# Packing the five score levels of the HGRN2 scan into 64-column strips of two PSUM banks, with one PE wait per block

A Trainium2 kernel in raw Bass, reviewed for correctness before it was run.

## The reference

~~~python
import math
import jax, jax.numpy as jnp
from jax import lax
import numpy as np
D_MODEL = 1024
BATCH = 1
SEQ = 2048
DEPTH = 1
D_MIX = D_MODEL
HG_HEADS = 4
HG_DK = 128
HG_DV = 128
HG_WIDTH = HG_HEADS * HG_DV
HG_CHUNK = 64
AT_HEADS = 8
AT_HEAD_DIM = 64
AT_WIDTH = AT_HEADS * AT_HEAD_DIM
DILATED_PATTERNS = ((128, 1), (512, 4), (2048, 16))
ATT_BLOCK = 128
ROPE_THETA = 10000.0
NORM_EPS = 1e-6
IN_SPLITS = (HG_HEADS * HG_DK, HG_HEADS * HG_DK, HG_WIDTH, HG_WIDTH,
             AT_WIDTH, AT_WIDTH, AT_WIDTH, AT_WIDTH)
IN_COLS = sum(IN_SPLITS)
kernel_name = "hgrn2_dilated_attn_parallel_hybrid"
def rms_norm(x, w):
    xf = x.astype(jnp.float32)
    y = xf * lax.rsqrt(jnp.mean(xf * xf, axis=-1, keepdims=True) + NORM_EPS)
    return y * w.astype(jnp.float32)
def rope(x, positions):
    half = x.shape[-1] // 2
    inv_freq = 1.0 / (ROPE_THETA ** (jnp.arange(half, dtype=jnp.float32) / half))
    ang = positions.astype(jnp.float32)[:, None] * inv_freq[None, :]
    cos = jnp.cos(ang)[:, None, :]
    sin = jnp.sin(ang)[:, None, :]
    x1, x2 = x[..., :half], x[..., half:]
    return jnp.concatenate([x1 * cos - x2 * sin, x2 * cos + x1 * sin], axis=-1)
def hgrn2_mixer(q, f_logit, i, lb):
    B, S, H, DK = q.shape
    DV = i.shape[-1]
    C = HG_CHUNK
    nC = S // C
    log_f = jnp.logaddexp(jnp.log(lb), jnp.log1p(-lb) + jax.nn.log_sigmoid(f_logit))
    k = -jnp.expm1(log_f)
    q = jax.nn.silu(q)
    def chunks(t):
        return t.reshape(B, nC, C, H, t.shape[-1]).transpose(1, 0, 3, 2, 4)
    causal = (jnp.arange(C)[:, None] >= jnp.arange(C)[None, :])[:, :, None]
    def step(state, inp):
        qc, kc, vc, gc = inp
        b = jnp.cumsum(gc, axis=2)
        o_inter = jnp.einsum('bhck,bhkv->bhcv', qc * jnp.exp(b), state)
        diff = b[:, :, :, None, :] - b[:, :, None, :, :]
        decay = jnp.exp(jnp.where(causal, diff, -jnp.inf))
        scores = jnp.einsum('bhtk,bhtsk,bhsk->bhts', qc, decay, kc)
        o_intra = jnp.einsum('bhts,bhsv->bhtv', scores, vc)
        b_last = b[:, :, -1:, :]
        k_dec = kc * jnp.exp(b_last - b)
        new_state = jnp.exp(b_last[:, :, 0, :])[..., None] * state + \
            jnp.einsum('bhsk,bhsv->bhkv', k_dec, vc)
        return new_state, o_inter + o_intra
    state0 = jnp.zeros((B, H, DK, DV), jnp.float32)
    _, out = lax.scan(step, state0, (chunks(q), chunks(k), chunks(i), chunks(log_f)))
    return out.transpose(1, 0, 3, 2, 4).reshape(B, S, H, DV)
def dilated_window_attention(q, k, v, window, dilation):
    B, S, H, Dh = q.shape
    span = window // dilation
    assert span <= ATT_BLOCK
    BLK = ATT_BLOCK
    L = S // dilation
    nb = -(-L // BLK)
    Lp = nb * BLK
    def to_sub(t):
        t = t.reshape(B, L, dilation, H, Dh).transpose(0, 2, 3, 1, 4)
        return jnp.pad(t, ((0, 0), (0, 0), (0, 0), (0, Lp - L), (0, 0)))
    def band(t):
        tp = jnp.pad(t, ((0, 0), (0, 0), (0, 0), (BLK, 0), (0, 0)))
        tp = tp.reshape(B, dilation, H, nb + 1, BLK, Dh)
        return jnp.concatenate([tp[:, :, :, :-1], tp[:, :, :, 1:]], axis=-2)
    qb = to_sub(q).reshape(B, dilation, H, nb, BLK, Dh)
    kb = band(to_sub(k))
    vb = band(to_sub(v))
    s = jnp.einsum('bdhnqc,bdhnkc->bdhnqk', qb, kb) * (Dh ** -0.5)
    qi = jnp.arange(BLK)[:, None]
    kj = jnp.arange(2 * BLK)[None, :]
    dist = qi + BLK - kj
    key_idx = jnp.arange(nb)[:, None, None] * BLK + kj[None] - BLK
    valid = (dist >= 0)[None] & (dist <= span)[None] & (key_idx >= 0)
    s = jnp.where(valid, s, -jnp.inf)
    m = jnp.max(s, axis=-1, keepdims=True)
    p = jnp.exp(s - m)
    l = jnp.sum(p, axis=-1, keepdims=True)
    o = jnp.einsum('bdhnqk,bdhnkc->bdhnqc', p, vb) / l
    lse = (m + jnp.log(l))[..., 0]
    o = o.reshape(B, dilation, H, Lp, Dh)[:, :, :, :L].transpose(0, 3, 1, 2, 4).reshape(B, S, H, Dh)
    lse = lse.reshape(B, dilation, H, Lp)[..., :L].transpose(0, 3, 1, 2).reshape(B, S, H)
    return o, lse
def setup_inputs(seed: int = 0) -> dict:
    key = jax.random.key(seed)
    ks = jax.random.split(key, 8)
    x = jax.random.normal(ks[0], (BATCH, SEQ, D_MODEL), jnp.float32)
    norm_w = 1.0 + 0.02 * jax.random.normal(ks[1], (DEPTH, D_MODEL), jnp.float32)
    w_in = jax.random.normal(ks[2], (DEPTH, D_MODEL, IN_COLS), jnp.float32) * D_MODEL ** -0.5
    hgrn_lb_logits = 0.5 * jax.random.normal(ks[3], (DEPTH + 1, HG_HEADS * HG_DK), jnp.float32)
    hg_norm_w = 1.0 + 0.02 * jax.random.normal(ks[4], (DEPTH, HG_HEADS * HG_DV), jnp.float32)
    w_out = jax.random.normal(ks[5], (DEPTH, D_MIX, D_MODEL), jnp.float32) * D_MIX ** -0.5
    final_norm_w = 1.0 + 0.02 * jax.random.normal(ks[6], (D_MODEL,), jnp.float32)
    return {"x": x, "norm_w": norm_w, "w_in": w_in, "hgrn_lb_logits": hgrn_lb_logits,
            "hg_norm_w": hg_norm_w, "w_out": w_out, "final_norm_w": final_norm_w}
def reference(x, norm_w, w_in, hgrn_lb_logits, hg_norm_w, w_out, final_norm_w):
    B, S, _ = x.shape
    positions = jnp.arange(S, dtype=jnp.int32)
    lb_table = jnp.cumsum(jax.nn.softmax(hgrn_lb_logits.astype(jnp.float32), axis=0), axis=0)
    split_points = list(np.cumsum(IN_SPLITS)[:-1])
    h = x
    for layer in range(DEPTH):
        u = rms_norm(h, norm_w[layer])
        proj = jnp.einsum('bsd,dc->bsc', u, w_in[layer].astype(jnp.float32))
        hg_q, hg_f, hg_i, hg_z, at_q, at_k, at_v, at_z = jnp.split(proj, split_points, axis=-1)
        lb = jnp.clip(lb_table[layer], 1e-6, 1.0 - 1e-6).reshape(HG_HEADS, HG_DK)
        o_hg = hgrn2_mixer(hg_q.reshape(B, S, HG_HEADS, HG_DK),
                           hg_f.reshape(B, S, HG_HEADS, HG_DK),
                           hg_i.reshape(B, S, HG_HEADS, HG_DV), lb)
        g = hg_norm_w[layer].astype(jnp.float32).reshape(HG_HEADS, HG_DV)
        o_hg = o_hg * lax.rsqrt(jnp.mean(o_hg * o_hg, axis=-1, keepdims=True) + NORM_EPS) * g
        o_hg = o_hg.reshape(B, S, HG_WIDTH) * jax.nn.silu(hg_z)
        q = rope(at_q.reshape(B, S, AT_HEADS, AT_HEAD_DIM), positions)
        k = rope(at_k.reshape(B, S, AT_HEADS, AT_HEAD_DIM), positions)
        v = at_v.reshape(B, S, AT_HEADS, AT_HEAD_DIM)
        outs, lses = [], []
        for window, dilation in DILATED_PATTERNS:
            o_i, lse_i = dilated_window_attention(q, k, v, window, dilation)
            outs.append(o_i)
            lses.append(lse_i)
        mix_w = jax.nn.softmax(jnp.stack(lses, axis=0), axis=0)[..., None]
        o_at = jnp.sum(mix_w * jnp.stack(outs, axis=0), axis=0)
        o_at = o_at.reshape(B, S, AT_WIDTH) * jax.nn.silu(at_z)
        mixed = jnp.concatenate([o_hg, o_at], axis=-1)
        y = jnp.einsum('bsc,cd->bsd', mixed, w_out[layer].astype(jnp.float32))
        h = h + y.astype(h.dtype)
    return rms_norm(h, final_norm_w).astype(x.dtype)
_drawn_inputs = setup_inputs
def setup_inputs(seed=0):
    import zlib
    import numpy as np
    out = dict(_drawn_inputs(seed))
    spreads = {}
    factors = {'norm_w': 4.613, 'hgrn_lb_logits': 2.71, 'hg_norm_w': 7.514, 'final_norm_w': 2.738}
    for name, (base, spread) in spreads.items():
        noise = np.random.default_rng([zlib.crc32(name.encode()), seed]).standard_normal(out[name].shape)
        drawn = base * np.exp(spread * noise) if base else spread * noise
        out[name] = __import__('jax').numpy.asarray(drawn.astype(out[name].dtype))
    for name, factor in factors.items():
        out[name] = (out[name] * factor).astype(out[name].dtype)
    return out
~~~

## The kernel before

This version passed the check below.

Parts that the change does not touch are left out, as marked.

~~~python
import itertools
from contextlib import ExitStack
import numpy as np
import concourse.bass as bass
from concourse import mybir
F32 = mybir.dt.float32
F32R = mybir.dt.float32r
I32 = mybir.dt.int32
ALU = mybir.AluOpType
ACT = mybir.ActivationFunctionType
P = 128
SEQ, D = 2048, 1024
KT_N = D // P
TILES = SEQ // P
HG_UNITS, AT_UNITS = 4, 4
DENSE = HG_UNITS
AT_BLOCKS = AT_UNITS * 4
AT_TILES = AT_UNITS * 16
HG_PIECES = 4 * (2 * HG_UNITS + 3)
GC = 256
PIECES = 4
X_SLOTS = 4
Q_SLOTS = 3
NEAR_SLOTS = 3
FAR_SLOTS = 6
AT_SLOTS = 3
MX_SLOTS = 4
BLOCKS = 4
BT = SEQ // BLOCKS
CH = BT // P
HD = 64
EPS = 1e-6
PARTS = 8
LEVELS = 5
MASKED = -1e30
ONE = 1
HG_BLOCKS = HG_UNITS * BLOCKS
HG_TILES = ((3, 3, 3, 3), (4, 4, 4, 4), (4, 4, 4, 4), (2, 3, 6, 5))
SPLIT_AT = (1, 4, 7, 10)
def hg_steps():
    steps = [("N", 0, 0), ("G", 0, 0), ("G", 0, 1), ("P", 0, 0)] + [("V", 0, i) for i in range(2)]
    steps += [("G", 0, 2), ("G", 0, 3), ("K", 0, 0), ("L", 0, 0), ("P", 0, 1)]
    steps += [("V", 0, 2), ("V", 0, 3)] + [("T", 0, t) for t in range(4)]
    for n in range(HG_BLOCKS):
        u, b = divmod(n, BLOCKS)
        tile = sum(HG_TILES[u][:b]) + (4 if u == 0 else 0)
        tiles = [("T", u, tile + i) for i in range(HG_TILES[u][b])]
        steps.append(("M", u, b))
        if n + 1 < HG_BLOCKS:
            steps += [("K", *divmod(n + 1, BLOCKS)), ("L", *divmod(n + 1, BLOCKS))]
        if b == 0 and u > 0:
            steps += [("V", u, 2), ("V", u, 3)]
        if n + 2 < HG_BLOCKS:
            steps.append(("P", *divmod(n + 2, BLOCKS)))
        else:
            steps += tiles[:2]
# ... lines 57 to 70 left out
HG_STEPS = hg_steps()
# ... lines 72 to 89 left out
def far_runs(tile):
    runs, kk, many = [], 0, tile // CH % BLOCKS + 1
    while kk < many:
        run = min(many - kk, FAR_SLOTS - far_slot(tile, kk) % FAR_SLOTS)
        runs.append((kk, run))
        kk += run
    return runs
def far_loads(tile):
    return sum(len(far_runs(z)) for z in range(tile % 2, tile + 1, 2))
def build(nc, x, w_groups, w_units, w_out, norm_w, gate_g, lb_logits, final_w, rope, near_mask, far_mask, tri_masks, out):
    vg_dram = nc.dram_tensor("values_gates", (HG_UNITS, SEQ, GC), F32, kind="Internal").ap()
    v_dram = nc.dram_tensor("values", (2, SEQ, GC), F32, kind="Internal").ap()
    mixed_dram = nc.dram_tensor("mixed", (SEQ, D // 2), F32, kind="Internal").ap()
    at_dram = nc.dram_tensor("attended", (D // 2, SEQ), F32, kind="Internal").ap()
    wt_dram = nc.dram_tensor("mix_weights", (AT_BLOCKS, 2, 2, BT), F32, kind="Internal").ap()
    stat_dram = nc.dram_tensor("far_stats", (AT_BLOCKS, BT * 4), F32, kind="Internal").ap()
    with ExitStack() as ctx:
        BASE = 1152
        def at(name, start, shape, dt=F32):
            return nc.alloc_sbuf_tensor_at(name, [P] + list(shape), dt, offset=BASE + 4 * start)
        def sem(name):
            return ctx.enter_context(nc.semaphore(name))
        bank = [ctx.enter_context(nc.psum_tensor(f"bank{i}", [P, 512], F32)) for i in range(8)]
        U_HI, U_LO, W_AT, STAGE, IDENT, SG, VG, ROOM_AT, NW = 0, 16384, 32768, 40960, 41984, 42112, 42368, 42880, 57040
        ROOM = NW - ROOM_AT
# ... lines 115 to 138 left out
        r = Room()
        tri = r.take(3 * P).bitcast(I32).rearrange("p (m t) -> p m t", m=3)
        lb_all, omlb_all = r.take(HG_UNITS), r.take(HG_UNITS)
        lb, omlb = r.take(1), r.take(1)
# ... lines 143 to 149 left out
        q_in = r.take(BT)
        st = r.take(CH, P)
        k_tok = r.take(CH, P)
        states = [r.take(CH, P) for _ in range(2)]
# ... lines 154 to 196 left out
        w16, _ = take("w16", [2, 2, CH])
        u_raw = at("u_raw", U_LO, [KT_N, SEQ])
        wo_hi = [u_hi[:, :, 512 * s:512 * s + 512] for s in range(2)]
        wo_lo = [u_lo[:, :, 512 * s:512 * s + 512] for s in range(2)]
        wo_raw = [u_raw[:, :, 512 * s:512 * s + 512] for s in range(2)]
        strips = iter([U + SEQ * k + D + 512 * z for U in (U_HI, U_LO) for k in range(KT_N) for z in range(2)])
        def late(name, shape, dt=F32):
            where = [next(strips) for _ in range(int(np.prod(shape)) // 512)]
            assert where[-1] - where[0] < D
            return at(name, where[0], shape, dt)
        mT_hi = [late(f"mT_hi{s}", [KT_N, P], F32R) for s in range(2)]
        mT_lo = [late(f"mT_lo{s}", [KT_N, P], F32R) for s in range(2)]
        xr = [late(f"xr{s}", [D]) for s in range(MX_SLOTS)]
        hh = [late(f"hh{s}", [D]) for s in range(2)]
        hsq, fw = late("hsq", [D]), late("fw", [D])
        at_in = [late(f"at_in{s}", [4, P]) for s in range(AT_SLOTS)]
        mx = [late(f"mx{s}", [D // 2]) for s in range(MX_SLOTS)]
        last_gate = late("last_gate", [BT])
        ms_f, rs_f, o_half = at("ms_f", STAGE, [TILES]), at("rs_f", STAGE + TILES, [TILES]), at("o_half", STAGE + 2 * TILES, [1])
        def gate_of(n):
            return last_gate[:, :] if n == AT_BLOCKS - 1 else gate[:, :]
        def y_bank(t, half):
            return ((bank[0], bank[7]) if t == 0 or t % 2 else (bank[3], bank[6]))[half]
        def turn_bank(t):
            return (bank[0], bank[7])[t] if t < 2 else bank[1 + t % 2]
        const_ready, tri_landed, lb_landed = sem("const_ready"), sem("tri_landed"), sem("lb_landed")
        lb_step, lb_ready, g_landed = sem("lb_step"), sem("lb_ready"), sem("g_landed")
        x_landed0, x_landed1, xsq_done = sem("x_landed0"), sem("x_landed1"), sem("xsq_done")
        rstd_done, xn_done, xT_done = sem("rstd_done"), sem("xn_done"), sem("xT_done")
        un_done, uhi_done, ulo_done = sem("un_done"), sem("uhi_done"), sem("ulo_done")
        w_landed0, w_landed1, hi_done = sem("w_landed0"), sem("w_landed1"), sem("hi_done")
        lo_done, vz_ready, sig_done = sem("lo_done"), sem("vz_ready"), sem("sig_done")
        gate_done, gated, vg_stored0 = sem("gate_done"), sem("gated"), sem("vg_stored0")
        vg_stored1, q_ready, f_ready = sem("vg_stored1"), sem("q_ready"), sem("f_ready")
        sq_done, f_read, q_read = sem("sq_done"), sem("f_read"), sem("q_read")
        fk_ready, lev_ready, lev_mm = sem("fk_ready"), sem("lev_ready"), sem("lev_mm")
        lev_read, kt_mm, kt_read = sem("lev_read"), sem("kt_mm"), sem("kt_read")
        u_mm, st_ready, o_mm = sem("u_mm"), sem("st_ready"), sem("o_mm")
        osq_done, rs_done, out_done0 = sem("osq_done"), sem("rs_done"), sem("out_done0")
        out_done1, vg_loaded0, vg_loaded1 = sem("out_done1"), sem("vg_loaded0"), sem("vg_loaded1")
        out_stored0, out_stored1, cur_ready = sem("out_stored0"), sem("out_stored1"), sem("cur_ready")
        passed_sp, passed_dve, passed_pool = sem("passed_sp"), sem("passed_dve"), sem("passed_pool")
        lb_cur = sem("lb_cur")
# ... lines 240 to 272 left out
        AHEAD = 12
        def fillers(tile, first, many):
            at_ = AHEAD + 6 * tile + first
            return fill[at_:at_ + many]
        def dst_of(piece):
            if piece < HG_PIECES:
# ... lines 279 to 281 left out
            if piece < HG_PIECES + 2:
                kind, half = 2, piece - HG_PIECES
            else:
                kind, half = divmod((piece - HG_PIECES - 2) % 6, 2)
            st_ = stage[piece % 2][:, :, :].rearrange("p a b -> p (a b)").rearrange("p (k c) -> p k c", k=4)
            rows = slice(4 * half, 4 * half + 4)
            if kind == 2:
                return z_hi[:, rows, :], z_lo[:, rows, :], st_
            cols = slice(P * kind, P * kind + P)
            return w_hi[1][:, rows, cols], w_lo[1][:, rows, cols], st_
        def gather_keys(queue, n, heads=(0, 1)):
            cols = slice((n % BLOCKS) * BT, (n % BLOCKS + 1) * BT)
            for h in heads:
                for z in range(2):
                    queue.dma_start(ks[h][64 * z:64 * z + 64, cols].bitcast(F32),
                                    turned[z][64 + 32 * h:96 + 32 * h, :, :].bitcast(F32)).then_inc(ks_landed[h], 16)
        def first_raw(i):
            return stage[i][:, :, :] if i < 2 else w_raw[:, 2 * (i - 2):2 * (i - 2) + 2, :]
        def vz_bank(t, beside):
            if beside == "queries":
                return bank[0]
            return {"prologue": (bank[7], bank[0]), "hgrn": (bank[7], bank[5]), "dense": (bank[1], bank[2])}[beside][t % 2]
        def value_bank(u, t):
            return "queries" if u == HG_UNITS - 1 and t >= 5 and t % 2 else "hgrn"
        def unit_pieces(v):
            first = HG_PIECES + 2 + 6 * (v - 1)
            return range(first, first + 6)
        ctx.enter_context(nc.allow_non_contiguous_dma(reason="strips of 512 bytes and more"))
        block = ctx.enter_context(nc.Block())
        @block.sync
        def _(sp):
# ... lines 313 to 345 left out
            sp.dma_start(g_all, gate_g).then_inc(g_landed, 16)
            sp.dma_start(tri, tri_masks).then_inc(tri_landed, 16)
            for step in range(TILES + 5):
                if step >= 5:
# ... lines 350 to 410 left out
            def gather_queries(n, h):
                for z in range(2):
                    src = turned[z][32 * h:32 * h + 32, :, :].bitcast(F32).rearrange("p a b -> p (a b)")
                    sp.dma_start(qd[(2 * n + h) % Q_SLOTS][64 * z:64 * z + 64, :, :].bitcast(F32).rearrange("p a b -> p (a b)"),
                                 src[:, None, :].to_broadcast([32, 2, 2 * BT])).then_inc(qd_landed[h], 16)
            load_piece(2 * DENSE + 2, 2)
            load_piece(2 * DENSE + 2, 3)
# ... lines 418 to 541 left out
        def _(pe):
            def split_matmuls(dst, lhs_hi, lhs_lo, rhs_hi, rhs_lo, done, pieces=None):
                for k in range(KT_N):
                    if pieces is not None and k % 2 == 0:
                        pe.wait_ge(lo_done, pieces + k // 2 + 1)
                    yield nc.tensor.matmul(dst, lhs_hi(k), rhs_hi(k), start=(k == 0), stop=False)
# ... lines 548 to 551 left out
                    yield last
            def run(matmuls):
                for _ in matmuls:
                    pass
            def phase1_tile(U, t, beside):
                if t >= 2:
                    pe.wait_ge(sig_done, U * 16 + (t - 1))
                if beside == "queries":
                    pe.wait_ge(q_read, HG_BLOCKS + ONE)
                if beside == "hgrn" and t % 2:
                    pe.wait_ge(st_ready, steps_before("M", ("T", U - 1, t)) + ONE)
                sl = slice(t * P, (t + 1) * P)
                yield from split_matmuls(vz_bank(t, beside)[:, 0:GC],
                                         lambda k: u_hi[:, k, sl], lambda k: u_lo[:, k, sl],
                                         lambda k: w_hi[0][:, k, :], lambda k: w_lo[0][:, k, :], vz_ready,
                                         U * 8 if t == 0 else None)
            pe.wait_ge(const_ready, 16 + 1)
            pe.sem_inc(lev_mm, LEVELS)
            def x_transposes(t):
                pe.wait_ge(xn_done, t + 1)
                if t >= 2:
                    pe.wait_ge(un_done, t - 1)
                for k in range(KT_N):
                    last = nc.tensor.transpose(bank[1 + 2 * (t % 2) + k // 4][:, (k % 4) * P:(k % 4 + 1) * P],
                                               xn[t % 2][:, k * P:(k + 1) * P], ident[:, :])
                last.then_inc(xT_done, 1)
            def idle_transposes(many):
                for _ in range(many):
                    nc.tensor.transpose(bank[5][:, 0:P], ident[:, :], ident[:, :])
            idle_transposes(28)
            x_transposes(0)
            idle_transposes(12)
            x_transposes(1)
            for t in range(TILES):
                if 1 <= t < TILES - 2:
                    x_transposes(t + 2)
                pe.wait_ge(ulo_done, t + 1)
                matmuls = phase1_tile(0, t, "prologue")
                if t == 0:
                    run(itertools.islice(matmuls, 16))
                    x_transposes(2)
                run(matmuls)
            level_ops = [(base_k, base_q), (lev8, lev8), (lev16, lev16), (lev32, lev32), (lev64, lev64)]
            COMPACT = 3
            def queries(u, b):
                n = BLOCKS * u + b
                if n == 0:
                    pe.wait_ge(sig_done, TILES)
                sl = slice(b * BT, (b + 1) * BT)
                pe.wait_ge(q_read, u * 4 + (b + ONE))
                yield from split_matmuls(bank[0][:, :], lambda k: w_hi[1][:, k, 0:P], lambda k: w_lo[1][:, k, 0:P],
                                         lambda k: u_hi[:, k, sl], lambda k: u_lo[:, k, sl], q_ready,
                                         u * 8 + 4 if b == 0 else None)
            def forgets(u, b):
                sl = slice(b * BT, (b + 1) * BT)
                pe.wait_ge(f_read, u * 4 + (b + ONE))
                yield from split_matmuls(bank[1][:, :], lambda k: w_hi[1][:, k, P:GC], lambda k: w_lo[1][:, k, P:GC],
                                         lambda k: u_hi[:, k, sl], lambda k: u_lo[:, k, sl], f_ready)
            def scan_block(u, b, beside, many):
                pe.wait_ge(lev_ready, u * 4 + (b + 1 + ONE))
                pe.wait_ge(kt_read, u * 4 + (b + ONE))
                for c in range(CH):
                    last = nc.tensor.transpose(bank[4][:, c * P:(c + 1) * P], kb[:, c * P:(c + 1) * P], ident[:, :])
                last.then_inc(kt_mm, 1)
                for l, (ka, qa) in enumerate(level_ops):
                    pe.wait_ge(lev_read, u * (4 * LEVELS) + (b * LEVELS + l + 1))
                    for c in range(CH):
                        if l == COMPACT:
                            last = nc.tensor.matmul(bank[2 + l % 2][0:64, c * 64:(c + 1) * 64], ka[:, c * P:c * P + 64],
                                                    qa[:, c * P + 64:(c + 1) * P], start=True, stop=True)
                        elif 0 < l < LEVELS - 1:
                            later = qa[:, c * P:(c + 1) * P].rearrange("p (n s h) -> p n s h", s=2, h=4 << l)[:, :, 1, :]
                            last = nc.tensor.matmul(bank[2 + l % 2][:, c * P // 2:(c + 1) * P // 2],
                                                    ka[:, c * P:(c + 1) * P], later, start=True, stop=True)
                        elif l == 0:
                            last = nc.tensor.matmul(bank[2 + l % 2][:, c * P:(c + 1) * P], ka[:, c * P:(c + 1) * P],
                                                    qa[:, c * P:(c + 1) * P], start=True, stop=True)
                        else:
                            last = nc.tensor.matmul(bank[2 + l % 2][0:64, c * P + 64:(c + 1) * P],
                                                    ka[:, c * P:c * P + 64], qa[:, c * P + 64:(c + 1) * P],
                                                    start=True, stop=True)
                    last.then_inc(lev_mm, 1)
                    run(itertools.islice(beside, many))
                pe.wait_ge(kt_read, u * 4 + (b + 1 + ONE))
                pe.wait_ge(vg_loaded[b % 2], u * 32 + 16 * (b // 2 + 1))
                pe.wait_ge(st_ready, u * 4 + (b + ONE))
                pe.wait_ge(sig_done, TILES + steps_before("T", ("M", u, b)) // 2 * 2)
                for c in range(CH):
                    last = nc.tensor.matmul(bank[5][:, c * P:(c + 1) * P], k_tok[:, c, :], vg_blk[b % 2][:, c, 0:P],
                                            start=True, stop=True)
                last.then_inc(u_mm, 1)
                run(beside)
            def read_out(u, b):
                pe.wait_ge(st_ready, u * 4 + (b + 1 + ONE))
                pe.wait_ge(out_done0, u * 2 + (b + 1) // 2 + ONE)
                pe.wait_ge(out_done1, u * 2 + (b // 2 + ONE))
                for c in range(CH):
                    nc.tensor.matmul(bank[6][:, c * P:(c + 1) * P], st[:, c, :], vg_blk[b % 2][:, c, 0:P],
                                     start=True, stop=False)
                    last = nc.tensor.matmul(bank[6][:, c * P:(c + 1) * P], q_in[:, c * P:(c + 1) * P],
                                            states[b % 2][:, c, :], start=False, stop=True)
                last.then_inc(o_mm, 1)
            def value_tile(u, t):
                yield from phase1_tile(u + 1, t, value_bank(u, t))
            started = set()
            for at_, (kind, u, b) in enumerate(HG_STEPS):
                if kind == "P":
                    if (kind, u, b) not in started:
                        run(queries(u, b))
                    run(forgets(u, b))
                elif kind == "M":
                    after_it = next((k, v, z) for k, v, z in HG_STEPS[at_ + 1:] if k in "PT")
                    started.add(after_it)
                    if after_it[0] == "P":
                        scan_block(u, b, queries(*after_it[1:]), 3)
                    else:
                        scan_block(u, b, value_tile(*after_it[1:]), 5)
                elif kind == "O":
                    read_out(u, b)
                elif kind == "T" and (kind, u, b) not in started:
                    run(value_tile(u, b))
            def filler_matmuls(kind, n, part):
                v, b = divmod(n, BLOCKS)
                bk = bank[filler_bank(kind, n)]
                if part == 0:
                    if kind == "A":
                        pe.wait_ge(lo_done, HG_PIECES - 4 if v == 0 else unit_pieces(v)[2])
                        if n >= 1:
                            pe.wait_ge(a_read, 1)
                        if n >= 2:
                            pe.wait_ge(b_read, n)
                    elif kind == "B":
                        pe.wait_ge(lo_done, HG_PIECES - 4 if v == 0 else unit_pieces(v)[4])
                        if n >= 1:
                            pe.wait_ge(b_read, 1)
                        if n >= 2:
                            pe.wait_ge(z_done, n - 1)
                    else:
                        pe.wait_ge(lo_done, HG_PIECES + 2 if v == 0 else unit_pieces(v)[5] + 1)
                        pe.wait_ge(a_read, min(n + 2, AT_BLOCKS))
                        if n + 1 == AT_BLOCKS:
                            pe.wait_ge(b_read, AT_BLOCKS)
                sl = slice(b * BT, (b + 1) * BT)
                if kind == "Z":
                    wh, wl = z_hi[:, :, :], z_lo[:, :, :]
                else:
                    cols = slice(0, P) if kind == "A" else slice(P, GC)
                    wh, wl = w_hi[1][:, :, cols], w_lo[1][:, :, cols]
                k = part
                yield nc.tensor.matmul(bk[:, :], wh[:, k, :], u_hi[:, k, sl], start=(k == 0), stop=False)
# ... lines 702 to 706 left out
            def filler(kind, n, part):
                for _ in filler_matmuls(kind, n, part):
                    pass
            def output_matmuls(t, half, k):
                if k == 0:
                    pe.wait_ge(mlo_done, t + 1)
                    if t == 0:
                        pe.wait_ge(wo_lo_pool, 2 * half + 2)
                        pe.wait_ge(wo_lo_dve, 2 * half + 2)
                        if half == 1:
                            pe.wait_ge(mlo_done, 2)
                    elif t == 1:
                        pe.wait_ge(hsum_done, half + 1)
                    elif t == 2:
                        pe.wait_ge(s_taken, 4 * AT_TILES)
                        pe.wait_ge(o_read, AT_TILES)
                    else:
                        pe.wait_ge(hsum_done, 2 * (t - 2) + half + 1)
                bk = y_bank(t, half)
                yield nc.tensor.matmul(bk[:, :], mT_hi[t % 2][:, k, :], wo_hi[half][:, k, :], start=(k == 0), stop=False)
                yield nc.tensor.matmul(bk[:, :], mT_hi[t % 2][:, k, :], wo_lo[half][:, k, :], start=False, stop=False)
                last = nc.tensor.matmul(bk[:, :], mT_lo[t % 2][:, k, :], wo_hi[half][:, k, :], start=False, stop=(k == KT_N - 1))
                if k == KT_N - 1:
                    last.then_inc(y_ready, 1)
                yield last
            out_fill = [(t, half, k) for t, half in ((0, 0), (0, 1), (1, 0)) for k in range(KT_N)]
            def between(T, first, many):
                if T <= AT_TILES - 4:
                    return itertools.chain.from_iterable(filler_matmuls(*f) for f in fillers(T, first, many))
                at_ = 6 * (T - (AT_TILES - 3)) + first - 2
                return itertools.chain.from_iterable(output_matmuls(*f) for f in out_fill[max(at_, 0):at_ + many])
            def mixed_transposes(t):
                pe.wait_ge(mx_landed[t % MX_SLOTS], 16 * (t // MX_SLOTS + 1))
# ... lines 740 to 755 left out
            for t in range(TILES):
                run(phase1_tile(DENSE + 1, t, "dense"))
            for kind, n, part in fill[0:AHEAD]:
                filler(kind, n, part)
            def key_tiles(h, T):
# ... lines 761 to 766 left out
                return bass.AP(tensor=own.tensor, offset=own.offset + b * BT + 32 * j, ap=[own.ap[0], [step, 2], [P, CH], [1, 32]])
            def scores(T, beside):
                n, j = divmod(T, CH)
                v, g = divmod(n, BLOCKS)
# ... lines 771 to 854 left out
            def turn_weights(n):
                pe.wait_ge(wts_ready, n + 1)
                pe.wait_ge(pt_far0, 4 * (n + 1))
                nc.tensor.matmul(bank[5][0:16, 0:P], w16[:, :, :, :].rearrange("p f h c -> p (f h c)"), ident[:, :],
                                 start=True, stop=True).then_inc(wt_mm, 1)
            for T in range(AT_TILES):
                scores(T, between(T, 0, 2))
# ... lines 862 to 904 left out
        def _(act):
# ... lines 906 to 914 left out
            def split_unit_hi(piece):
                hi, _, raw = dst_of(piece)
                act.wait_ge(w_landed[piece % 2], 16 * (piece // 2))
                nc.scalar.copy(hi, raw).then_inc(hi_done, 1)
            def phase1_tile(U, t, beside):
                vz = vz_bank(t, beside)
                act.wait_ge(vz_ready, U * 16 + (t + 1))
# ... lines 922 to 1020 left out
            def take_output(T):
# ... lines 1022 to 1027 left out
                half = 2 * P * (T % 2)
                nc.scalar.copy(o_nf[:, :, j * P:(j + 1) * P], bank[6][:, half:half + 2 * P].rearrange("p (f t) -> p f t", f=2)).then_inc(o_read, 1)
            def exp_differences(n):
                act.wait_ge(diff_done, n + 1)
                nc.scalar.activation(ea[:, :, :], ea[:, :, :], ACT.Exp)
                nc.scalar.activation(eb[:, :, :], eb[:, :, :], ACT.Exp).then_inc(exp_comb, 1)
            def load_out_weights(j):
                act.wait_ge(z_ready, AT_BLOCKS - 3 + j // 4)
                rows = slice(2 * (j % 4), 2 * (j % 4) + 2)
                nc.scalar.dma_start(wo_raw[j // 4][:, rows, :], w_out[j // 4, :, rows, :]).then_inc(wo_landed[j], 16)
            def out_weights_hi(j):
                act.wait_ge(wo_landed[j], 16)
                rows = slice(2 * (j % 4), 2 * (j % 4) + 2)
                nc.scalar.copy(wo_hi[j // 4][:, rows, :], wo_raw[j // 4][:, rows, :]).then_inc(wo_hi_done, 1)
            def mixed_hi(t):
                act.wait_ge(at_landed[t % AT_SLOTS], 16 * (t // AT_SLOTS + 1))
# ... lines 1044 to 1104 left out
        def _(pool):
# ... lines 1106 to 1111 left out
            def split_unit_lo(piece):
                hi, lo, raw = dst_of(piece)
                pool.wait_ge(hi_done, piece + 1)
                nc.gpsimd.tensor_tensor(lo, raw, hi.bitcast(F32), ALU.subtract).then_inc(lo_done, 1)
            def phase1_tile(U, t, beside):
                z = vg_tile[t % 2][:, P:GC]
                if not (isinstance(U, int) and U >= HG_UNITS):
# ... lines 1119 to 1149 left out
            for kind, u, b in HG_STEPS:
# ... lines 1151 to 1158 left out
                elif kind == "K":
# ... lines 1160 to 1166 left out
                    nc.gpsimd.tensor_scalar(fb, fb, omlb[:, 0:1], lb[:, 0:1], ALU.mult, ALU.add)
                    nc.gpsimd.tensor_scalar(kb, kb, omlb[:, 0:1], None, ALU.mult).then_inc(fk_ready, 1)
                elif kind == "O":
                    pool.wait_ge(osq_done, u * 4 + (b + 1 + ONE))
# ... lines 1171 to 1251 left out
        def _(dve):
            count = [0]
            def tick(ins):
                count[0] += 1
                ins.then_inc(dve_step, 1)
                return count[0]
            def settle(upto=None):
                dve.wait_ge(dve_step, upto or count[0])
            def restart():
# ... lines 1261 to 1270 left out
            for step in range(TILES + 2):
# ... lines 1272 to 1292 left out
                if step == 2:
                    dve.wait_ge(lb_landed, 16)
                    nc.vector.tensor_tensor(lb_tmp, lb_in[:, 0, :], lb_in[:, 1, :], ALU.max).then_inc(lb_step, 1)
                    dve.wait_ge(lb_step, 1)
                    nc.vector.tensor_tensor(lb_in, lb_in, lb_tmp[:, None, :].to_broadcast([P, 2, HG_UNITS]),
                                            ALU.subtract).then_inc(lb_step, 1)
                if step == 5:
# ... lines 1300 to 1309 left out
            dve.wait_ge(ulo_done, TILES)
            tick(nc.vector.memset(st, 0.0))
            tick(nc.vector.memset(Rb, 1.0))
            dve.wait_ge(tri_landed, 16)
            dve.sem_inc(lev_read, 2)
            def halves(ap, h):
                v_ = ap.rearrange("p (n s h) -> p n s h", s=2, h=h)
                return v_[:, :, 0, :], v_[:, :, 1, :]
            def bc(t_ap, side, h):
                v_ = t_ap.rearrange("p (n s) -> p n s", s=2)[:, :, side]
                return v_[:, :, None].to_broadcast([P, v_.shape[1], h])
            restart()
            def hg_part():
                for kind, u, b in HG_STEPS:
# ... lines 1324 to 1329 left out
                    elif kind == "L":
# ... lines 1331 to 1344 left out
                        settle()
                        tick(tt(A4[:, :, 2:4], A4[:, :, 2:4], A4[:, :, 1:2].to_broadcast([P, BT // 4, 2])))
                        A0, A1 = halves(Ab, 4)
                        R0, R1 = halves(Rb, 4)
# ... lines 1349 to 1362 left out
                        T4s = T4.rearrange("p (n s) -> p n s", s=2)
                        t4 = [T4s[:, :, z:z + 1].to_broadcast([P, BT // 8, 4]) for z in range(2)]
                        tick(tt(q0, q0, A0))
                        tick(tt(q1, Q1, t4[0]))
# ... lines 1367 to 1388 left out
                            settle(k_copied)
                            k_scaled = tick(tt(k0, k0, bc(tot[h], 1, h)))
                            settle(q_copied)
                            if h < 64:
                                q_scaled = tick(tt(q1, q1, bc(tot[h], 0, h)))
                            else:
                                dve.wait_ge(o_mm, u * 4 + (b + ONE))
                                i0, i1 = halves(q_in, h)
                                tick(tt(i1, q1, bc(tot[h], 0, h)))
                                tick(nc.vector.tensor_copy(i0, q0))
                        settle()
                        dve.sem_inc(lev_ready, 1)
                    elif kind == "M":
                        dve.wait_ge(o_mm, u * 4 + (b + ONE))
                        if b == 0:
                            tick(nc.vector.memset(states[0][:, 0, :], 0.0))
                        for l in range(LEVELS):
                            dve.wait_ge(lev_mm, u * 20 + (5 * b + l + 1 + LEVELS))
                            dve.wait_ge(lev_read, u * 20 + (5 * b + l + 2))
                            dve.sem_inc(passed_dve, 1)
                            settle()
                            src = bank[2 + l % 2][:, :].rearrange("p (c t) -> p c t", c=CH)
                            half = bank[2 + l % 2][:, 0:BT // 2].rearrange("p (c t) -> p c t", c=CH)
                            if l == 0:
                                last = nc.vector.copy_predicated(st, tri[:, l:l + 1, :].to_broadcast([P, CH, P]), src)
                            elif l < 3:
                                h = 4 << l
                                sel = tri[:, l:l + 1, 0:P // 2].to_broadcast([P, CH, P // 2])
                                into = st.rearrange("p c (n s h) -> p c n s h", s=2, h=h)[:, :, :, 1, :]
                                last = nc.vector.copy_predicated(into, sel.rearrange("p c (n h) -> p c n h", h=h),
                                                                 half.rearrange("p c (n h) -> p c n h", h=h))
                            elif l == 3:
                                tick(nc.vector.tensor_copy(st[0:32, :, 32:64], half[0:32, :, 0:32]))
                                last = nc.vector.tensor_copy(st[64:96, :, 96:128], half[32:64, :, 32:64])
                            else:
                                last = nc.vector.tensor_copy(st[0:64, :, 64:128], src[0:64, :, 64:128])
                            last.then_inc(lev_read, 1)
                        dve.wait_ge(u_mm, u * 4 + (b + 1 + ONE))
                        for c in range(CH):
                            if b == BLOCKS - 1 and c == CH - 1:
                                continue
                            settle()
                            nxt = states[b % 2][:, c + 1, :] if c < CH - 1 else states[(b + 1) % 2][:, 0, :]
                            tick(nc.vector.scalar_tensor_tensor(out=nxt, in0=states[b % 2][:, c, :],
                                                                scalar=tot[128][:, c:c + 1],
                                                                in1=bank[5][:, c * P:(c + 1) * P],
                                                                op0=ALU.mult, op1=ALU.add))
                        dve.wait_ge(lev_read, u * 20 + (5 * b + LEVELS + 2))
                        settle()
                        dve.sem_inc(st_ready, 1)
                    elif kind == "Z":
                        dve.wait_ge(rs_done, u * 4 + (b + 1 + ONE))
                        for c in range(CH):
                            last = (nc.vector.scalar_tensor_tensor(
                                out=vg_blk[b % 2][:, c, P:GC], in0=bank[6][:, c * P:(c + 1) * P],
                                scalar=rs_o[:, c:c + 1], in1=vg_blk[b % 2][:, c, P:GC], op0=ALU.mult, op1=ALU.mult))
                        last.then_inc((out_done0, out_done1)[b % 2], 1)
# ... lines 1446 to 1479 left out
            def lows(T, far):
# ... lines 1481 to 1483 left out
                for h in range(2):
                    first = 2 if j == 0 else 1
                    dve.wait_ge(s_ready, 3 * T + (2 + h if far else first))
                    if T >= 1:
                        dve.wait_ge(pt_mm, 3 * (T - 1) + (2 + h if far else 1))
                    if far:
                        src, msk, dst = bank[2 + h][:, 0:P * (g + 1)], far_m[:, BT - P * (g + 1):], p_far[:, h, 0:P * (g + 1)]
                    else:
                        src, msk, dst = bank[1][:, h * 2 * P + lo:(h + 1) * 2 * P], near_m[:, lo:], p_near[:, h, lo:]
                    stt = (st_far if far else st_near)[n % 2]
                    nc.vector.tensor_tensor_reduce(out=dst, in0=src, in1=msk, scale=1.0, scalar=3e38, op0=ALU.add, op1=ALU.min,
                                                   accum_out=stt[:, j, h:h + 1]).then_inc(s_taken, 1)
            def take_far0(T):
# ... lines 1497 to 1529 left out
            def out_weights_lo(j):
                dve.wait_ge(wo_hi_done, j + 1)
                rows = slice(2 * (j % 4), 2 * (j % 4) + 2)
                tt(wo_lo[j // 4][:, rows, :], wo_raw[j // 4][:, rows, :], wo_hi[j // 4][:, rows, :].bitcast(F32), ALU.subtract)\
                    .then_inc(wo_lo_dve, 1)
            def mixed_lo(t):
# ... lines 1536 to 1539 left out
            def residual(z, q):
# ... lines 1541 to 1544 left out
                cols = slice(512 * q, 512 * q + 512)
                tt(hh[z % 2][:, cols], y_bank(z, q)[:, :], xr[z % MX_SLOTS][:, cols], ALU.add).then_inc(hsum_done, 1)
            rope_a(0)
            rope_first(0)
# ... lines 1549 to 1629 left out
def kernel(x, norm_w, w_in, hgrn_lb_logits, hg_norm_w, w_out, final_norm_w):
# ... lines 1631 to 1664 left out
    args = [nc.dram_tensor(k, a.shape, mybir.dt.from_np(a.dtype), kind="ExternalInput").ap() for k, a in arrays.items()]
    out = nc.dram_tensor("out_0", (SEQ, D), F32, kind="ExternalOutput").ap()
# ... lines 1667 to 1670 left out
~~~

## The change

The change rewrites the intra-chunk score matmuls so that each produces a 64 by 64 or 64-key result on one half of the PE columns. Adjacent matmuls can then fall on different column tiles of the array. The smaller results let all five levels of a block sit in banks 2 and 3 at once through `level_bank` and `level_cols`. The PE therefore waits once per block for the previous block's reads, issues all levels without a break, and runs the side matmuls (queries or value tile) afterwards. The Vector engine merges each level into `st` from the new layout.

~~~diff
--- before.py
+++ after.py
@@ -31,8 +31,9 @@
 HD = 64
 EPS = 1e-6
 PARTS = 8
 LEVELS = 5
+COMPACT = 3
 MASKED = -1e30
 ONE = 1
 HG_BLOCKS = HG_UNITS * BLOCKS
 HG_TILES = ((3, 3, 3, 3), (4, 4, 4, 4), (4, 4, 4, 4), (2, 3, 6, 5))
@@ -214,8 +215,13 @@
         last_gate = late("last_gate", [BT])
         ms_f, rs_f, o_half = at("ms_f", STAGE, [TILES]), at("rs_f", STAGE + TILES, [TILES]), at("o_half", STAGE + 2 * TILES, [1])
         def gate_of(n):
             return last_gate[:, :] if n == AT_BLOCKS - 1 else gate[:, :]
+        def level_bank(l):
+            return bank[2] if l < 2 else bank[3]
+        def level_cols(l, i):
+            first = (0, 256, 0, 256, 384)[l] + 64 * i
+            return slice(first, first + 64)
         def y_bank(t, half):
             return ((bank[0], bank[7]) if t == 0 or t % 2 else (bank[3], bank[6]))[half]
         def turn_bank(t):
             return (bank[0], bank[7])[t] if t < 2 else bank[1 + t % 2]
@@ -591,9 +597,8 @@
                     run(itertools.islice(matmuls, 16))
                     x_transposes(2)
                 run(matmuls)
             level_ops = [(base_k, base_q), (lev8, lev8), (lev16, lev16), (lev32, lev32), (lev64, lev64)]
-            COMPACT = 3
             def queries(u, b):
                 n = BLOCKS * u + b
                 if n == 0:
                     pe.wait_ge(sig_done, TILES)
@@ -606,33 +611,28 @@
                 sl = slice(b * BT, (b + 1) * BT)
                 pe.wait_ge(f_read, u * 4 + (b + ONE))
                 yield from split_matmuls(bank[1][:, :], lambda k: w_hi[1][:, k, P:GC], lambda k: w_lo[1][:, k, P:GC],
                                          lambda k: u_hi[:, k, sl], lambda k: u_lo[:, k, sl], f_ready)
-            def scan_block(u, b, beside, many):
+            def scan_block(u, b, beside):
                 pe.wait_ge(lev_ready, u * 4 + (b + 1 + ONE))
                 pe.wait_ge(kt_read, u * 4 + (b + ONE))
                 for c in range(CH):
                     last = nc.tensor.transpose(bank[4][:, c * P:(c + 1) * P], kb[:, c * P:(c + 1) * P], ident[:, :])
                 last.then_inc(kt_mm, 1)
+                pe.wait_ge(lev_read, u * (4 * LEVELS) + (b * LEVELS + 2))
                 for l, (ka, qa) in enumerate(level_ops):
-                    pe.wait_ge(lev_read, u * (4 * LEVELS) + (b * LEVELS + l + 1))
                     for c in range(CH):
-                        if l == COMPACT:
-                            last = nc.tensor.matmul(bank[2 + l % 2][0:64, c * 64:(c + 1) * 64], ka[:, c * P:c * P + 64],
-                                                    qa[:, c * P + 64:(c + 1) * P], start=True, stop=True)
-                        elif 0 < l < LEVELS - 1:
-                            later = qa[:, c * P:(c + 1) * P].rearrange("p (n s h) -> p n s h", s=2, h=4 << l)[:, :, 1, :]
-                            last = nc.tensor.matmul(bank[2 + l % 2][:, c * P // 2:(c + 1) * P // 2],
-                                                    ka[:, c * P:(c + 1) * P], later, start=True, stop=True)
-                        elif l == 0:
-                            last = nc.tensor.matmul(bank[2 + l % 2][:, c * P:(c + 1) * P], ka[:, c * P:(c + 1) * P],
-                                                    qa[:, c * P:(c + 1) * P], start=True, stop=True)
-                        else:
-                            last = nc.tensor.matmul(bank[2 + l % 2][0:64, c * P + 64:(c + 1) * P],
-                                                    ka[:, c * P:c * P + 64], qa[:, c * P + 64:(c + 1) * P],
-                                                    start=True, stop=True)
+                        later = qa[:, c * P:(c + 1) * P].rearrange("p (n s h) -> p n s h", s=2, h=4 << l)[:, :, 1, :] if 0 < l < COMPACT else None
+                        for z in range(1 if l >= COMPACT else 2):
+                            keys = slice(c * P + 64 * z, c * P + 64 * z + 64)
+                            if l == 0:
+                                rows, cols, queries_ = z, level_cols(0, c), qa[:, keys]
+                            elif l < COMPACT:
+                                rows, cols, queries_ = z, level_cols(l, c), later
+                            else:
+                                rows, cols, queries_ = c % 2, level_cols(l, c // 2), qa[:, c * P + 64:(c + 1) * P]
+                            last = nc.tensor.matmul(level_bank(l)[64 * rows:64 * rows + 64, cols], ka[:, keys], queries_, start=True, stop=True)
                     last.then_inc(lev_mm, 1)
-                    run(itertools.islice(beside, many))
                 pe.wait_ge(kt_read, u * 4 + (b + 1 + ONE))
                 pe.wait_ge(vg_loaded[b % 2], u * 32 + 16 * (b // 2 + 1))
                 pe.wait_ge(st_ready, u * 4 + (b + ONE))
                 pe.wait_ge(sig_done, TILES + steps_before("T", ("M", u, b)) // 2 * 2)
@@ -662,11 +662,11 @@
                 elif kind == "M":
                     after_it = next((k, v, z) for k, v, z in HG_STEPS[at_ + 1:] if k in "PT")
                     started.add(after_it)
                     if after_it[0] == "P":
-                        scan_block(u, b, queries(*after_it[1:]), 3)
+                        scan_block(u, b, queries(*after_it[1:]))
                     else:
-                        scan_block(u, b, value_tile(*after_it[1:]), 5)
+                        scan_block(u, b, value_tile(*after_it[1:]))
                 elif kind == "O":
                     read_out(u, b)
                 elif kind == "T" and (kind, u, b) not in started:
                     run(value_tile(u, b))
@@ -1406,23 +1406,30 @@
                             dve.wait_ge(lev_mm, u * 20 + (5 * b + l + 1 + LEVELS))
                             dve.wait_ge(lev_read, u * 20 + (5 * b + l + 2))
                             dve.sem_inc(passed_dve, 1)
                             settle()
-                            src = bank[2 + l % 2][:, :].rearrange("p (c t) -> p c t", c=CH)
-                            half = bank[2 + l % 2][:, 0:BT // 2].rearrange("p (c t) -> p c t", c=CH)
+                            src = level_bank(l)[:, level_cols(l, 0).start:level_cols(l, CH if l < COMPACT else CH // 2).start]
+                            src = src.rearrange("p (c t) -> p c t", t=64)
                             if l == 0:
-                                last = nc.vector.copy_predicated(st, tri[:, l:l + 1, :].to_broadcast([P, CH, P]), src)
-                            elif l < 3:
+                                sel = tri[:, l:l + 1, :].rearrange("p m (z t) -> p m z t", z=2).to_broadcast([P, CH, 2, 64])
+                                last = nc.vector.copy_predicated(st.rearrange("p c (z t) -> p c z t", z=2), sel,
+                                                                 src[:, :, None, :].to_broadcast([P, CH, 2, 64]))
+                            elif l < COMPACT:
                                 h = 4 << l
                                 sel = tri[:, l:l + 1, 0:P // 2].to_broadcast([P, CH, P // 2])
                                 into = st.rearrange("p c (n s h) -> p c n s h", s=2, h=h)[:, :, :, 1, :]
                                 last = nc.vector.copy_predicated(into, sel.rearrange("p c (n h) -> p c n h", h=h),
-                                                                 half.rearrange("p c (n h) -> p c n h", h=h))
-                            elif l == 3:
-                                tick(nc.vector.tensor_copy(st[0:32, :, 32:64], half[0:32, :, 0:32]))
-                                last = nc.vector.tensor_copy(st[64:96, :, 96:128], half[32:64, :, 32:64])
+                                                                 src.rearrange("p c (n h) -> p c n h", h=h))
                             else:
-                                last = nc.vector.tensor_copy(st[0:64, :, 64:128], src[0:64, :, 64:128])
+                                for z in range(2):
+                                    into = st.rearrange("p (i z) t -> p z i t", z=2)[:, z]
+                                    if l == COMPACT:
+                                        tick(nc.vector.tensor_copy(into[0:32, :, 32:64], src[64 * z:64 * z + 32, :, 0:32]))
+                                        last = nc.vector.tensor_copy(into[64:96, :, 96:128], src[64 * z + 32:64 * z + 64, :, 32:64])
+                                    else:
+                                        last = nc.vector.tensor_copy(into[0:64, :, 64:128], src[64 * z:64 * z + 64, :, :])
+                                    if z == 0:
+                                        tick(last)
                             last.then_inc(lev_read, 1)
                         dve.wait_ge(u_mm, u * 4 + (b + 1 + ONE))
                         for c in range(CH):
                             if b == BLOCKS - 1 and c == CH - 1:
~~~

## The check

The check is the build for the chip, then a run in the instruction-level simulator with its race detector on. The run must end, and the outputs must be finite and agree with the reference within bounds. The ways it can end:

A. it passes
B. a data race: two accesses to the same memory (SBUF, PSUM or DRAM) that nothing orders, a PSUM bank conflict among them
C. a semaphore race: a wait that different increments can meet, or an increment or clear that is not ordered with a wait and can change what the wait sees
D. deadlock or hang: instructions wait on each other for ever, whether the build finds the cycle, the simulator stops, or the run times out
E. NaN or inf turns up in an output or on the way
F. wrong values: finite, but they differ from the reference by more than the check allows
G. a read of memory that was never written or still holds another tile's data, or an access out of bounds
H. the build refuses the kernel: no space, an operand or instruction that the hardware rules do not allow, or a check of the builder such as low-precision accumulation
I. the chip stops the program with an error

## The review, before the run

**Layout.** With CH = 4, `level_cols` gives these strips:
- Bank 2: level 0 in columns 0–255, level 1 in 256–511.
- Bank 3: level 2 in 0–255, level 3 in 256–383, level 4 in 384–511.

No strips overlap, and the DVE slice ends (256, 512, 256, 384, 512) match.

**Level 0.** PE writes rows `64*z` with keys and queries of the same half. DVE broadcasts the 64 columns over both halves. The base mask should select only pairs within one half, so the wrong-half copies are never taken. The shapes `[P, CH, 2, 64]` agree for destination, mask and source.

**Levels 1 and 2.** The keys are split in two, and the output partition equals the key index. The compacted `later` queries are unchanged. Safe.

**Levels 3 and 4.** PE uses `rows = c % 2` and column strip `c // 2`. DVE uses `"p (i z) t -> p z i t"`, so c = 2i + z, which matches. Level 3 reads rows 64z..+32 and 64z+32..+32 into partitions 0 and 64, the same blocks as before. Every start partition is a multiple of 32, and every strip read has been written.

**DVE bookkeeping.** The z = 0 copies are ticked and the last z = 1 copy carries `lev_read`. The next `settle()` and the final `lev_read` wait cover them all. There is still one `lev_read` increment per level.

**Counts.** PE waits `lev_read >= 20u + 5b + 2`. The initial 2 plus five per earlier block makes this exactly "all earlier blocks read". `lev_mm` starts at 5 and gains one per level, so the DVE waits are met in order. No semaphore gained another incrementer.

**Moved side work.** `run(beside)` now follows the U matmuls. The queries path already finished 9 of its 24 matmuls there. The value path occurs only at the last two blocks, with tiles 5 and 11 in bank 0. Nothing visible needs them before `kt_read` or `u_mm`, so no cycle shows.

**Flags.** Every level matmul has `start=True, stop=True`. Clearing written-bits elsewhere in the bank harms nothing, since no level accumulates. Output at partition 64 is a legal column tile.

**Least trusted place: sharing of banks 2 and 3 between PE and DVE inside one block.** The old code alternated `bank[2 + l % 2]`. Its wait `lev_read >= ... + l + 1` meant level l−2 had been read before that bank was written again, so PE and DVE were never in one bank together.

That per-level wait is gone, but DVE's wait is still per level: `lev_mm >= u*20 + (5*b + l + 1 + LEVELS)`. Take u = 0, b = 0:
- PE finishes level 0 and `lev_mm` becomes 6.
- DVE's level-0 wait is for 6, so `copy_predicated` may read bank 2, columns 0–255, on all partitions.
- PE has no wait before level 1 and issues eight matmuls into bank 2, columns 256–511, on the same four quadrants.

Nothing orders these two. Bank 3 repeats the pattern: DVE may read level 2 while PE writes levels 3 and 4, and read level 3 while PE writes level 4. It happens in all 16 blocks.

Disjoint bytes do not help. The Trainium skill's PSUM page says a PE write and a VectorE read in one bank and quadrant collide even at different columns. It asks for semaphores by bank. The rest of this kernel mostly respects that: `vz_bank` places 256-column tiles in separate banks, even borrowing bank 5 behind a `st_ready` wait.

To close it, DVE could wait for level 1's increment before reading level 0, and for level 4's before reading level 2. Neither wait exists. The one doubt is whether the detector works by bank or by bytes. The split halves of bank 6 in `take_output` hint at some sharing, but the lines that order them are not shown.

Chances: A 17%, B 74%, C 1%, D 2%, E 1%, F 2%, G 1%, H 2%, I 0%.

Forecast: B

## The result

The version failed with a data race.

~~~text
PsumBankConflict: PSUM bank conflict (core 0): DVE READ(bank2) and the earlier PE WRITE(bank2) both use PSUM bank 2, partitions 0-31, and nothing orders them: the earlier instruction is PE instruction #763 and engine DVE is only synchronized with PE instructions through #756. Two engines may not access one 2048-byte PSUM bank within the same 32-partition quadrant at the same time, reads included and whether or not their bytes overlap (here partitions 0-63 on PE and 0-127 on DVE): the bank is one single-ported RAM per partition and the hardware does not arbitrate. On trn2 the NEFF runs to completion and NRT reports TRAINIUM_NC_ERROR_TYPE_PSUM_COLLISION (NRT_EXEC_COMPLETED_WITH_ERR, code 1004), a colliding read can return corrupted data and a colliding Activation or DVE write is mostly dropped; measured for every pairing of a PE write, an Activation read or write and a DVE read or write in one block, clean across quadrants and across banks. Order the two with a semaphore wait, or put them on different banks. (neuron-cc's scheduler fences such pairs, in a pass concourse does not run; Tile serializes the accesses to each PSUM bank.)
Prior Instruction I-2177 :  PE Matmult out=[dt.float32@bank2_set+448:[[512, 64], [1, 64]]] in=[dt.float32@room_64_set+6702:[[14160, 128], [16, 8], [1, 8]], dt.float32@room_64_set+6694:[[14160, 128], [1, 64]]] start_tensor_calc=True stop_tensor_calc=True tile_size=(128, 64) tile_position=(0, 0) 
Current Instruction I-14358 : DVE CopyPredicated wait:S[dve_step]>=39 out=[dt.float32@room_64_set+8870:[[14160, 128], [1, 512]]] in=[dt.int32@room_64_set:[[14160, 128], [0, 4], [1, 128]], dt.float32@bank2_set:[[512, 128], [64, 4], [0, 2], [1, 64]]]  update:S[lev_read]++1
~~~

## The repair

A later version passed the same check. Against the failing version:

~~~diff
--- before.py
+++ after.py
@@ -1397,19 +1397,19 @@
                                 tick(tt(i1, q1, bc(tot[h], 0, h)))
                                 tick(nc.vector.tensor_copy(i0, q0))
                         settle()
                         dve.sem_inc(lev_ready, 1)
                     elif kind == "M":
                         dve.wait_ge(o_mm, u * 4 + (b + ONE))
                         if b == 0:
                             tick(nc.vector.memset(states[0][:, 0, :], 0.0))
                         for l in range(LEVELS):
-                            dve.wait_ge(lev_mm, u * 20 + (5 * b + l + 1 + LEVELS))
+                            dve.wait_ge(lev_mm, u * 20 + (5 * b + (2 if l < 2 else LEVELS) + LEVELS))
                             dve.wait_ge(lev_read, u * 20 + (5 * b + l + 2))
                             dve.sem_inc(passed_dve, 1)
                             settle()
                             src = level_bank(l)[:, level_cols(l, 0).start:level_cols(l, CH if l < COMPACT else CH // 2).start]
                             src = src.rearrange("p (c t) -> p c t", t=64)
                             if l == 0:
                                 sel = tri[:, l:l + 1, :].rearrange("p m (z t) -> p m z t", z=2).to_broadcast([P, CH, 2, 64])
                                 last = nc.vector.copy_predicated(st.rearrange("p c (z t) -> p c z t", z=2), sel,
                                                                  src[:, :, None, :].to_broadcast([P, CH, 2, 64]))
~~~

## Why

The change put two or three levels of one block into one PSUM bank at once, and nothing kept PE and the Vector engine out of that bank at the same time. `level_bank` is `return bank[2] if l < 2 else bank[3]`. Levels 0 and 1 therefore share bank 2, and levels 2, 3 and 4 share bank 3.

On the PE side one wait precedes the loop: `pe.wait_ge(lev_read, u * (4 * LEVELS) + (b * LEVELS + 2))`. It says that every read of the earlier blocks is done. After it PE issues all five levels without waiting for the Vector engine, and each level's last matmul increments `lev_mm`.

On the Vector side the wait stayed per level: `dve.wait_ge(lev_mm, u * 20 + (5 * b + l + 1 + LEVELS))`. For level 0 that is 20u + 5b + 6, which the end of level 0 alone satisfies. The `copy_predicated` may then read bank 2 while PE is still writing level 1 into it.

The message fits this to the instruction. The PE output starts at column 448 = 256 + 64 * 3, which is `level_cols(1, 3)`, so it is level 1 with c = 3. Its query pattern, `[16, 8], [1, 8]`, is `later` with h = 8. The query offset 6702 lies 8 past the key offset 6694, so the keys start at the chunk, which makes z = 0.

In the order c0z0, c0z1, and so on to c3z0, that is the seventh matmul of level 1. With consecutive numbering the last matmul of level 0 is 763 − 7 = #756. That is exactly how far DVE "is only synchronized". The DVE instruction reads bank 2 from column 0 with `[64, 4], [0, 2], [1, 64]`, the broadcast level-0 source.

The byte ranges, columns 448–511 and 0–255, do not overlap. The message says overlap does not matter.

The old code alternated `bank[2 + l % 2]` and waited before level l until level l−2 had been read. Putting only that wait back under the new layout would not help: before level 1 it asks for 20u + 5b + 2, a value reached before this block's level 0 is read (not run).

The repair changes one line: `(2 if l < 2 else LEVELS) + LEVELS`. The wait for level 0 rises from 6 to 7, plus 20u + 5b, so level 1 must be finished first. That removes the reported conflict.

The wait for level 2 rises from 8 to 10, so PE has finished levels 3 and 4 before bank 3 is read. Level 3 rises from 9 to 10, which adds nothing once DVE has passed level 2's wait. Levels 1 and 4 keep their values.

In the other direction, the unchanged `lev_read` wait keeps PE's next block out until all five reads are done. The longer waits make no cycle, because PE waits for no `lev_read` between levels of one block. This is real ordering and so a cure, not a way to silence the check.

The moved `run(beside)`, the split of keys into halves, the masks and the copies for levels 3 and 4 are untouched by the repair. The version that passed contains them all.

The instruction number also gives the block. Counting PE's transposes and matmuls in program order, with 24 matmuls to each `split_matmuls`, there are 552 before `HG_STEPS`, 192 in the two P and four T steps before the first M, 4 transposes of `kb`, 8 matmuls of level 0 and 7 of level 1. That makes 763, so the reported block is u = 0, b = 0. No run shows the bank 3 conflict, since the check stopped at bank 2. The time the later Vector start costs is not shown.

## On a chip

Yes, wherever the two accesses fall in time together. The Trainium skill's page "PSUM — Partial Sum Buffer" says that a matmul write and a VectorE read in one bank and quadrant raise PSUM_COLLISION (status 1004) even at disjoint columns, and that colliding reads mostly return wrong data, which here would go into `st` wherever the mask selects them. How often the two would meet on a chip is not shown.

## The review in hindsight

The forecast was right, and so was the cause. The deciding step was to compare the two waits with numbers: "PE finishes level 0 and `lev_mm` becomes 6", DVE's level-0 wait is for 6, and PE has no wait before its eight level-1 matmuls into the same bank. The message names that very pair.

The review also named the cure that the later version carries: wait for level 1 before reading level 0, and for level 4 before reading level 2. Its clearances of the layout, the mask and the moved side work agree with the version that passed.

It left open "whether the detector works by bank or by bytes" and kept 17% for a pass. The message settles that: the detector works by bank and quadrant.

## What to carry to other kernels

When a change packs more results into one PSUM bank, list for each bank every write and every read of the round and check that a wait orders each pair on different engines, not just each read after the write it consumes. Disjoint columns do not separate two engines: look for a different bank, a different 32-partition quadrant or a semaphore wait that orders the two accesses. When a wait is moved out of a loop, recompute the waits on the other side too, because a per-step count that was sound with alternating banks can be too small once the banks are grouped.
